# A change to a kernel

A Trainium2 kernel in raw Bass. Each change is traced through the code before it is run; then its result is given, and at the end why.

## The inputs

From the reference program:

~~~python
D_MODEL = 2048
BATCH = 1
SEQ = 256
DEPTH = 1
DEC_BATCH = 8
DEC_SEQ = 8
PAST_LEN = 2048
PAGE_SIZE = 128
HG_HEADS = 8
HG_DK = 128
HG_DV = 128
HG_WIDTH = HG_HEADS * HG_DV
HG_CHUNK = 64
DA_HEADS = 8
DA_DH = 64
DA_DV = 2 * DA_DH
DA_WIDTH = DA_HEADS * DA_DV
N_BUCKETS = 32
REL_MAX_DISTANCE = 128
Q_BLOCK = 128
D_FF = ((8 * D_MODEL // 3 + 255) // 256) * 256
RMS_EPS = 1e-6
NEG_INF = -1e30
_IN_SIZES = (HG_HEADS * HG_DK, HG_HEADS * HG_DK, HG_WIDTH, HG_WIDTH,
             2 * DA_HEADS * DA_DH, 2 * DA_HEADS * DA_DH, DA_WIDTH, D_MODEL, D_MODEL)
IN_SPLIT_POINTS = tuple(int(s) for s in np.cumsum(_IN_SIZES)[:-1])
N_IN = int(sum(_IN_SIZES))
kernel_name = 'hgrn2_diffattn_gated_hybrid_step'
_drawn_inputs = setup_inputs
def setup_inputs(seed: int = 0) -> dict:
    key = jax.random.key(seed)
    ks = jax.random.split(key, 26)
    n_pages = PAST_LEN // PAGE_SIZE
    n_used = DEC_BATCH * n_pages
    n_pool = n_used + max(1, n_used // 4)
    f32 = jnp.float32
    def nrm(k, shape, scale):
        return jax.random.normal(k, shape, f32) * scale
    def gain(k, shape):
        return 1.0 + 0.02 * jax.random.normal(k, shape, f32)
    page_table = jax.random.permutation(ks[5], n_pool)[:n_used].reshape(DEC_BATCH, n_pages).astype(jnp.int32)
    return {
        'x_prompt': nrm(ks[0], (BATCH, SEQ, D_MODEL), 1.0),
        'x_sample': nrm(ks[1], (DEC_BATCH, DEC_SEQ, D_MODEL), 1.0),
        'cache_k': nrm(ks[2], (DEPTH, n_pool, PAGE_SIZE, 2 * DA_HEADS, DA_DH), 1.0),
        'cache_v': nrm(ks[3], (DEPTH, n_pool, PAGE_SIZE, DA_HEADS, DA_DV), 1.0),
        'state_hgrn': nrm(ks[4], (DEPTH, DEC_BATCH, HG_HEADS, HG_DK, HG_DV), 0.5),
        'page_table': page_table,
        'norm_mix_pre': gain(ks[6], (DEPTH, D_MODEL)),
        'norm_mix_post': gain(ks[7], (DEPTH, D_MODEL)),
        'norm_ffn_pre': gain(ks[8], (DEPTH, D_MODEL)),
        'norm_ffn_post': gain(ks[9], (DEPTH, D_MODEL)),
        'w_in': nrm(ks[10], (DEPTH, D_MODEL, N_IN), D_MODEL ** -0.5),
        'hg_lb_logits': nrm(ks[11], (DEPTH + 1, HG_HEADS * HG_DK), 0.1),
        'hg_norm_w': gain(ks[12], (DEPTH, HG_DV)),
        'da_lambda_q1': nrm(ks[13], (DEPTH, DA_DH), 0.1),
        'da_lambda_k1': nrm(ks[14], (DEPTH, DA_DH), 0.1),
        'da_lambda_q2': nrm(ks[15], (DEPTH, DA_DH), 0.1),
        'da_lambda_k2': nrm(ks[16], (DEPTH, DA_DH), 0.1),
        'da_subln_w': gain(ks[17], (DEPTH, DA_DV)),
        'rel_bias_table': nrm(ks[18], (N_BUCKETS, 2 * DA_HEADS), 0.5),
        'w_branch_hg': nrm(ks[19], (DEPTH, HG_WIDTH, D_MODEL), HG_WIDTH ** -0.5),
        'w_branch_da': nrm(ks[20], (DEPTH, DA_WIDTH, D_MODEL), DA_WIDTH ** -0.5),
        'w_out': nrm(ks[21], (DEPTH, D_MODEL, D_MODEL), D_MODEL ** -0.5),
        'w_ffn_up': nrm(ks[22], (DEPTH, D_MODEL, 2 * D_FF), D_MODEL ** -0.5),
        'w_ffn_down': nrm(ks[23], (DEPTH, D_FF, D_MODEL), D_FF ** -0.5),
    }
def setup_inputs(seed=0):
    import zlib
    import numpy as np
    out = dict(_drawn_inputs(seed))
    spreads = {}
    factors = {'norm_mix_post': 3.429,
     'norm_ffn_pre': 3.44,
     'norm_ffn_post': 4.814,
     'hg_norm_w': 6.201,
     'da_subln_w': 4.38}
    for name, (base, spread) in spreads.items():
        noise = np.random.default_rng([zlib.crc32(name.encode()), seed]).standard_normal(out[name].shape)
        drawn = base * np.exp(spread * noise) if base else spread * noise
        out[name] = jnp.asarray(drawn.astype(out[name].dtype))
    for name, factor in factors.items():
        out[name] = (out[name] * factor).astype(out[name].dtype)
    return out
~~~

## The kernel

This version passes the check below. Parts that the changes do not touch are left out, as marked.

~~~python
from contextlib import ExitStack
import concourse.bass as bass
from concourse import mybir
ALU = mybir.AluOpType
ACT = mybir.ActivationFunctionType
AX_X = mybir.AxisListType.X
F32 = mybir.dt.float32
F32R = mybir.dt.float32r
I32 = mybir.dt.int32
P = 128
D_MODEL, D_FF = 2048, 5632
SEQ, NB, NQ = 256, 8, 8
T = SEQ + NB * NQ
HEADS, MAPS, DH, DV = 8, 16, 64, 128
PAGE, PAGES, POOL = 128, 16, 160
PAST = PAGE * PAGES
CHUNK, CHUNKS = 64, T // 64
# ... lines 18 to 20 left out
LAM_INIT = 0.2
# ... lines 22 to 25 left out
BIAS_L = 384
# ... lines 27 to 34 left out
LAST = NB - 1
# ... lines 36 to 39 left out
        self.use, self.ahead = {}, {}
# ... lines 41 to 66 left out
class Steps:
    def __init__(self, sem, names, lead=0):
        self.sem, self.names, self.lead, self.next = sem, names.split(), lead, 0
    def at(self, rnd, name):
        return len(self.names) * (rnd + self.lead) + self.names.index(name) + 1
    def begin(self):
        self.next = 0
    def done(self, ins, name):
        assert self.names[self.next] == name, (self.names[self.next], name)
        self.next += 1
        ins.then_inc(self.sem, 1)
    def last(self, rnd):
        return self.at(rnd, self.names[-1])
def build(nc, xT, ck, cv, st, pt, w_in, w_hg, w_da, w_out, w_up, w_dn, nrm, hgw, lbl, lamv,
          table, c_ident, c_scan, c_causal, c_own, c_pick, c_hot, c_coef,
          y_T, k_T, v_T, h_p, h_s):
    with ExitStack() as ctx:
        def sb(name, shape, dt=F32, where=None):
            return (where or ctx).enter_context(nc.sbuf_tensor(name, shape, dt))
        def sem(name):
            return ctx.enter_context(nc.semaphore(name))
# ... lines 88 to 92 left out
        ident = sb("ident", [P, P])
# ... lines 94 to 96 left out
        hg_w = sb("hg_w", [P, 2])
# ... lines 98 to 100 left out
        cf = sb("cf", [P, 1])
        neg_lam = sb("neg_lam", [P, 1])
        lam_s = sb("lam_s", [P, 8])
        pages = sb("pages", [1, NB * PAGES], I32)
        o_all = sb("o_all", [P, KT, T])
        o_hg, o_da = o_all[:, 0:HEADS, :], o_all[:, HEADS:, :]
        stage = [sb(f"stage{j}", [P, 4, T]) for j in range(2)]
        ps = ctx.enter_context(nc.psum_tensor("ps", [P, 8, 512], F32))
        at_ring = ExitStack()
        raw_all = sb("raw", [P, RING, 1024], F32, at_ring)
        raw = [raw_all[:, j, :] for j in range(RING)]
        at_in = ExitStack()
        x_hi = sb("x_hi", [P, KT, T], F32R, at_in)
        x_lo = sb("x_lo", [P, KT, T], F32R, at_in)
# ... lines 115 to 122 stand in the diff
        at_x = ExitStack()
        x_sq = [sb(f"x_sq{j}", [P, 2, T], F32, at_x) for j in range(3)]
        x_raw = sb("x_raw", [P, KT, T], F32, at_x)
        v_all = sb("v_all", [NB * NQ, HEADS * DV], F32, at_x)
# ... lines 127 to 133 left out
        at_r = ExitStack()
        mq, mk, mv = (sb(n, [P, T], F32, at_r) for n in ("mq", "mk", "mv"))
        s0 = sb("s0", [P, NB, DV], F32, at_r)
# ... lines 137 to 144 left out
        mxk = sb("mxk", [P, 6], F32, at_r)
        l_all = sb("l_all", [P, 2], F32, at_r)
        w_row = sb("w_row", [P, 1], F32, at_r)
        mx = sb("mx", [P, 4], F32, at_r)
# ... lines 149 to 155 stand in the diff
        kin = sb("kin", [P, T], F32, at_h)
        fg = sb("fg", [P, T], F32, at_h)
# ... lines 158 to 175 stand in the diff
        v_new = sb("v_new", [NQ, HEADS * DV], F32, at_mix)
        o_rows = sb("o_rows", [P, 2 * DV], F32, at_mix)
        o_second = sb("o_second", [P, HEADS, NQ], F32, at_mix)
        n_sq = sb("n_sq", [P, T + SEQ], F32, at_mix)
# ... lines 180 to 219 left out
        set_out = sem("set_out")
# ... lines 221 to 223 left out
        const_ready = sem("const_ready")
        x_landed = [sem(f"x_landed{q}") for q in range(8)]
        gain_landed = sem("gain_landed")
# ... lines 227 to 233 stand in the diff
        head_landed = sem("head_landed")
# ... lines 235 to 242 stand in the diff
        page_used = sem("page_used")
        mix_landed = sem("mix_landed")
        v_n_landed = sem("v_n_landed")
        k_pe = Steps(sem("k_pe"), "new s0 s1 s2 s3 ss", 1)
        k_act = Steps(sem("k_act"), "q silu g0 g1 g2 g3 p sq sh rt rt_da", 1)
        k_vec = Steps(sem("k_vec"), "new silu m0 m1 m2 near m3 mx nmx r w sl rs on og rs_da da", 1)
        v_pe = Steps(sem("v_pe"), "pt pn new ot", 1)
        v_act = Steps(sem("v_act"), "p0 pn o ot", 1)
        v_vec = Steps(sem("v_vec"), "p1 o", 1)
        q_zero = sem("q_zero")
        d_pe = Steps(sem("d_pe"), "ss")
        d_act = Steps(sem("d_act"), "h6 hh sq rt dh0 dh1")
        d_vec = Steps(sem("d_vec"), "l6 hl r n dl0 dl1")
        b_act = Steps(sem("b_act"), "e0 e1 e2 e3 hi0 hi1")
        b_vec = Steps(sem("b_vec"), "yh0 yh1 yd0 sum0 lo0 yd1 sum1 lo1")
        gate_landed = [sem(f"gate_landed{b}") for b in range(4)]
        x_back = sem("x_back")
        m_act = Steps(sem("m_act"), "c0 c1 c2 c3 sq")
        m_vec = Steps(sem("m_vec"), "part sum", 1)
        e_pe = Steps(sem("e_pe"), "ss rs")
        l_act = Steps(sem("l_act"), "q0 c0 q1 c1 q2 c2 q3 c3")
        l_vec = Steps(sem("l_vec"), "s0 s1 s2")
        e_act = Steps(sem("e_act"), "rt ha rs h0 h1 sq0 h2 h3 sq1 h4 h5 sq2 h6 h7 sq3 rt2")
        e_vec = Steps(sem("e_vec"), "rs na xa n0 x0 la l0 n1 x1 n2 x2 l1 n3 x3 l2 n4 x4 l3 n5 x5 l4"
                      " t0 n6 x6 l5 n7 x7 l6 t1 l7 t2 t3 sum rs2")
        e_pe2 = Steps(sem("e_pe2"), "ss")
        f_act = Steps(sem("f_act"), "e")
        f_vec = Steps(sem("f_vec"), "g gs u act")
        down_done = sem("down_done")
        g_act = Steps(sem("g_act"), "c0 c1 c2 c3 c4 c5 c6 c7 q0 q1 w")
        g_vec = Steps(sem("g_vec"), "p0 s0 p1 s1")
        t_act = Steps(sem("t_act"), "q0 w0 q1 w1 q2 w2 q3 w3 q4 w4 q5 w5 q6 w6 q7 w7")
        t_vec = Steps(sem("t_vec"), "s0 s1 s2 s3 s4 s5 s6")
        y_pe = Steps(sem("y_pe"), "ss rs p0 p1 p2 p3 p4")
        y_act = Steps(sem("y_act"), "rt y0 y1 y2 y3 y4")
        y_vec = Steps(sem("y_vec"), "rs n0 n1 n2 n3 n4 m5 y5 m6 y6 m7 y7 m8 y8")
# ... lines 279 to 283 left out
        def load(sp, r, slot, src, first=False):
            if not first:
                sp.wait_ge(lo_ready, r - RAW + 1)
            sp.dma_start(raw[slot][:, :], src).then_inc(raw_landed[slot], 16)
        def split_hi(act, r, slot, use, first=False):
# ... lines 289 to 291 left out
            act.activation(w_hi[slot % HALVES][:, :], raw[slot][:, :], ACT.Copy).then_inc(hi_ready, 1)
# ... lines 293 to 297 left out
        def first_hi(act, r, slot, use):
# ... lines 299 to 301 left out
            act.activation(w_hi[slot % HALVES][:, :], raw[slot][:, :], ACT.Copy).then_inc(hi_ready, 1)
# ... lines 303 to 308 left out
        def round_hi(act, r, kind, q):
# ... lines 310 to 312 left out
            act.activation(w_hi[q % HALVES][:, :], raw[ring_of(r).slot[kind, q]][:, :], ACT.Copy).then_inc(hi_ready, 1)
# ... lines 314 to 326 left out
        def products(pe, r, slot, xh, xl, bank, q, nq, free, by_bank=True):
# ... lines 328 to 337 left out
            for m in range(4):
# ... lines 339 to 341 left out
                for c in range(2):
                    first, last = q == 0 and c == 0, q == nq - 1 and c == 1
# ... lines 344 to 367 left out
        def in_products(pe, r, q, free, bank=0):
            products(pe, r, q, lambda c: x_hi[:, 2 * q + c, :], lambda c: x_lo[:, 2 * q + c, :], bank, q, 8, free)
        NT = [(0, P), (P, P), (2 * P, CHUNK)]
        ROOT_AT = [(0, 0), (1, 0), (0, 1)]
        def token_sums(pe, c, src, bank, at, **flags):
            b, col = ROOT_AT[c]
            for j in range(NT[c][1] // 32):
                t0 = NT[c][0] + 32 * j
# ... lines 376 to 404 left out
        def head_loads(pool, h):
            pool.wait_ge(h_pe.sem, h_pe.at(h - 1, "vk"))
            pool.wait_ge(h_vec.sem, h_vec.at(h - 1, "nmax"))
            for dst, tile in ((mq, DQT), (mk, DKT), (mv, DVT)):
                pool.dma_start(dst[:, :], uT[bass.ds(tile + h, 1)].rearrange("a p t -> (a p) t")).then_inc(head_landed, 16)
# ... lines 410 to 413 left out
        def state_load(pool, h):
            pool.wait_ge(h_vec.sem, h_vec.at(h, "nmax"))
            pool.dma_start(s0[:, :, :], st.rearrange("b h p v -> h p b v")[
                bass.ds(h, 1)].rearrange("a p b v -> (a p) b v")).then_inc(s0_landed, 16)
        def read_set(dve, s, to, stored, bank=0):
            dve.wait_ge(stage_free, stored)
            for m in range(4):
                bank_ready(dve, s, m, 8 * s + 8)
                dve.tensor_tensor(stage[to][:, m, :], ps[:, bank + m, 0:T], rs_all[:, :], ALU.mult).then_inc(set_out, 1)
        def hg_set(h):
            return FIRST - 1 + 2 * h
        def gate_set(g):
            return FIRST + 2 * g
        def act_head(act, q, h):
            x = stage[0]
            if q == 1:
                h_act.begin()
                act.wait_ge(set_out, 4 * hg_set(h) + 2)
                act.wait_ge(h_pool.sem, h_pool.last(h - 1))
                h_act.done(act.activation(kin[:, :], x[:, 1, :], ACT.Sigmoid), "ef")
            if q == 2:
                act.wait_ge(h_pe.sem, h_pe.at(h, "vk"))
                h_act.done(act.activation(v_tok[:, :, :], ps[:, 6, 0:2 * P].rearrange("p (c d) -> p c d", c=2),
                                          ACT.Copy), "tok")
                act.wait_ge(h_vec.sem, h_vec.at(h, "kin"))
                h_act.done(act.activation(lg[:, :], fg[:, :], ACT.Ln), "lg")
# ... lines 440 to 446 stand in the diff
                    for b, (c0, c1) in enumerate(((0, P), (P, 3 * P))):
                        k = 2 * m + b
                        ins = act.activation(s_at[:, m, c0:c1], s_at[:, m, c0:c1], ACT.Exp,
                                             bias=nmx[:, k:k + 1], accum_out=sm[:, k:k + 1])
# ... lines 451 to 474 stand in the diff
                dve.wait_ge(h_vec.sem, h_vec.at(h, name))
# ... lines 476 to 481 stand in the diff
                h_vec.done(dve.tensor_scalar(kin[:, :], fg[:, :], -1.0, 1.0, ALU.mult, ALU.add), "kin")
                dve.wait_ge(h_pe.sem, h_pe.at(h, "scores"))
                for m in range(2):
# ... lines 485 to 494 left out
                h_vec.done(dve.tensor_scalar(nmx[:, :], mx[:, :], -1.0, None, ALU.mult), "nmax")
            if q == 2:
                dve.wait_ge(h_act.sem, h_act.at(h, "lg"))
                chain(dve.tensor_tensor_scan(G[:, :], scan_keep[:, :], lg[:, :], 0.0, ALU.mult, ALU.add), "G")
                for t0, k, n in ((0, SEQ // CHUNK, CHUNK), (SEQ, NB, NQ)):
                    g = G[:, t0:t0 + k * n].rearrange("p (k n) -> p k n", n=n)
                    ins = dve.tensor_tensor(lg[:, t0:t0 + k * n].rearrange("p (k n) -> p k n", n=n),
                                            g[:, :, n - 1:n].broadcast_to([P, k, n]), g, ALU.subtract)
                h_vec.done(ins, "Gd")
# ... lines 504 to 511 stand in the diff
                chain(dve.tensor_scalar(rc[:, 2:4], rc[:, 2:4], neg_lam[:, 0:1], None, ALU.mult), "rcl")
                spans = ((0, P), (P, 3 * P))
                for b, (c0, c1) in enumerate(spans):
# ... lines 515 to 520 left out
            def new_state(b, bank):
                for k in range(4 * b, 4 * b + 4):
                    last = SEQ + NQ * k + NQ - 1
                    ins = dve.scalar_tensor_tensor(s0[:, k, :], s0[:, k, :], eG[:, last:last + 1],
# ... lines 525 to 547 stand in the diff
                                           ps[:, 4, 0:T]), "o")
            if q == 10:
                dve.wait_ge(h_pe.sem, h_pe.at(h, "ds_s"))
# ... lines 551 to 563 stand in the diff
                pe.wait_ge(head_landed, HEAD_LOADS * (h + 1))
                pe.wait_ge(v_vec.sem, v_vec.last(h - 1))
                for m in range(2):
                    own_q, own_k = mq[DH * m:DH * m + DH, :], mk[DH * m:DH * m + DH, :]
                    pe.matmul(ps[:, 4 + m, 0:P], own_q[:, 0:P], own_k[:, 0:P], start=True, stop=True)
                    ins = pe.matmul(ps[:, 4 + m, P:3 * P], own_q[:, P:SEQ], own_k[:, 0:SEQ], start=True, stop=True)
                h_pe.done(ins, "scores")
                for j in range(2):
                    ins = pe.transpose(ps[:, 6, j * P:(j + 1) * P], mv[:, j * P:(j + 1) * P], ident[:, :])
# ... lines 573 to 624 stand in the diff
            pool.wait_ge(set_out, 4 * s + 4)
            pool.dma_start(uT[bass.ds(tile, 4)].rearrange("c p t -> p c t"), stage[at][:, :, :]).then_inc(u_stored, 16)
        HEAD_STORES = 16 * 2
        def pool_head(pool, h):
# ... lines 629 to 635 stand in the diff
            if ahead is None:
                return
            back, kind, q = ahead
            rnd = r + back
# ... lines 640 to 647 left out
        def sync_round(sp, r):
            ring, page_of = ring_of(r), {}
            for kind, q in ring.slot:
                slot = ring.slot[kind, q]
                if kind in "KV":
# ... lines 653 to 655 left out
                    src = (ck if kind == "K" else cv)[bass.ds(page, 1)].rearrange("a p n -> (a p) n")
                else:
                    src = (branch_w(0, q) if kind == "D" and isinstance(r, int) and r == LAST
                           else w_granule(w_in, q, gate_set(r) if kind == "A" else hg_set(r + 1)))
                freed(sp, r, ring.ahead[kind, q])
                sp.dma_start(raw[slot][:, :], src).then_inc(raw_landed[slot], 16)
        def act_pages(act, r, what):
            if what == "q":
# ... lines 664 to 666 left out
                for m in range(2):
                    own = slice(DH * m, DH * m + DH)
# ... lines 669 to 682 left out
            elif what == "sq":
                act.wait_ge(h_vec.sem, h_vec.at(r, "o"))
# ... lines 685 to 694 left out
            elif what == "silu":
                act.wait_ge(set_out, 4 * hg_set(r) + 4)
                k_act.done(act.activation(n_e[:, :], stage[0][:, 3, :], ACT.Sigmoid), "silu")
            elif what == "p0":
                act.wait_ge(v_pe.sem, v_pe.at(r, "pt"))
# ... lines 700 to 712 left out
        def vec_pages(dve, r, what):
            def chain(ins, name):
                k_vec.done(ins, name)
                dve.wait_ge(k_vec.sem, k_vec.at(r, name))
# ... lines 717 to 739 left out
                dve.wait_ge(v_pe.sem, v_pe.at(r, "pt"))
# ... lines 741 to 1014 left out
        def act_pair(act, i):
            for k in range(8 if i == 0 else 0, 16):
# ... lines 1017 to 1021 left out
                if i == 0 and k == 8:
                    act_gate_in(act, 0, 0)
                    for b in range(2):
                        act.wait_ge(d_vec.sem, d_vec.at(0, "n"))
                        d_act.done(act.activation(in_halves(br_hi[1][:, half[b], :]), by_parity(o_da[:, half[b], :]), ACT.Copy,
                                                  scale=1.0 - LAM_INIT), f"dh{b}")
# ... lines 1028 to 1033 left out
        def act_samples(act):
# ... lines 1035 to 1039 left out
            d_act.done(act.activation(s_smp.rearrange("p (b t) -> p b t", b=4), ps[:, 0:4, T:T + P], ACT.Sqrt,
                                      scale=1.0 / DV, bias=eps_c[:, 0:1]), "rt")
# ... lines 1042 to 1174 left out
        def pe_last_set(pe):
# ... lines 1176 to 1179 left out
            for m in range(4):
                for q in qs:
                    wh = w_hi[q % HALVES][:, :].rearrange("p (c m k) -> p c m k", c=2, m=4)
                    wl = w_lo[q % HALVES][:, :].rearrange("p (c m k) -> p c m k", c=2, m=4)
                    for c in range(2):
                        k, last = 2 * q + c, q == 7 and c == 1
# ... lines 1186 to 1207 left out
        def act_hidden(act, j, at=0):
# ... lines 1209 to 1223 left out
        def vec_hidden(dve, j, at=0):
# ... lines 1225 to 1242 left out
        def vec_ffn_squares(dve, part):
            def add(a, b, name):
# ... lines 1245 to 1275 left out
        def pe_first_hidden(pe):
# ... lines 1277 to 1287 left out
            for i, (q, part) in enumerate(FIRST_UP):
# ... lines 1289 to 1291 left out
                    pe.wait_ge(e_act.sem, e_act.at(0, "rs"))
# ... lines 1293 to 1299 left out
                if i == GATE_END:
                    pe.wait_ge(e_vec.sem, e_vec.at(0, "sum"))
                    for e in range(2):
                        own = slice(T // 2 * e, T // 2 * e + T // 2)
# ... lines 1304 to 1309 left out
        def down(eng, do, end=None):
            for pas in range(2):
                def one(k, q, i, do):
# ... lines 1313 to 1452 left out
        def vec_rest(dve):
# ... lines 1454 to 1465 left out
            def chain(ins, name, st=e_vec):
                st.done(ins, name)
                dve.wait_ge(st.sem, st.at(0, name))
# ... lines 1469 to 1471 left out
            dve.wait_ge(e_pe.sem, e_pe.at(0, "rs"))
# ... lines 1473 to 1491 left out
            dve.wait_ge(e_act.sem, e_act.at(0, "rs"))
# ... lines 1493 to 1531 left out
            dve.wait_ge(y_pe.sem, y_pe.at(0, "rs"))
# ... lines 1533 to 1543 left out
        def pe_rest(pe):
# ... lines 1545 to 1555 left out
            pe.wait_ge(e_vec.sem, e_vec.at(0, "rs"))
# ... lines 1557 to 1561 left out
            def down_granule(pas, k, r, slot, use, q):
# ... lines 1563 to 1565 left out
                for m in range(8):
# ... lines 1567 to 1571 left out
                    add = dict(start=False, stop=q > 3, skip_group_check=q > 3)
# ... lines 1573 to 1578 left out
            def down_end(pas, k, r, slot, use, q):
# ... lines 1580 to 1582 left out
                for m in range(8):
                    c = slice(P * m, P * m + P)
                    for back in range(MERGED - 1, -1, -1):
                        at = (slot - back) % HALVES
                        xh, xl = paired(hid_hi[at][:, :]), paired(hid_lo[at][:, :])
                        add = dict(start=False, stop=True, skip_group_check=True)
# ... lines 1589 to 1606 left out
            pe.wait_ge(y_vec.sem, y_vec.at(0, "rs"))
            y_pe.done(spread_roots(pe, 0), "rs")
            pe.matmul(ps[:, 3, 0:T], ident[:, :], o_all[:, 3, :], start=True, stop=True)
            for b in range(len(Y_BANKS)):
# ... lines 1611 to 1617 left out
                for g in range(Y_PARTS[b][1] - Y_PARTS[b][0]):
                    ins = pe.matmul(ps[:, Y_BANKS[b] + g, 0:T], ident[:, :], ffn[:, 2 * b + g, :], start=False, stop=True,
                                    skip_group_check=True)
# ... lines 1621 to 1642 left out
        def _(act):
            for steps in (h_act, k_act, v_act):
                act.sem_inc(steps.sem, len(steps.names))
            act.wait_ge(u_vec.sem, u_vec.at(0, "ones"))
            act.activation(lam_s[:, 6:7], eps_c[:, 0:1], ACT.Copy)
            act.wait_ge(gain_landed, 16)
            for q in range(8):
# ... lines 1650 to 1654 left out
                if q > 2:
                    act.wait_ge(u_vec.sem, u_vec.at(0, f"a{q - 2}"))
                u_act.done(act.activation(x_sq[q and 1 + q % 2][:, :, :], x_raw[:, 2 * q:2 * q + 2, :], ACT.Square), f"s{q}")
                if q == 6:
                    act.wait_ge(u_vec.sem, u_vec.at(0, "lb_d"))
                    u_act.done(act.activation(lb_t[:, 3:5, :], lb_t[:, 3:5, :], ACT.Exp), "lb_e")
                    act.wait_ge(u_vec.sem, u_vec.at(0, "lam_d"))
# ... lines 1662 to 1672 left out
            for n in range(SETS_U - 1, FIRST):
# ... lines 1674 to 1676 left out
                act.activation(v_all[:, 512 * v:512 * v + 512], ps[0:NB * NQ, 4 + v, :], ACT.Copy).then_inc(new_v_kept, 1)
# ... lines 1678 to 1685 left out
        def _(dve):
            def chain(ins, name):
                u_vec.done(ins, name)
                dve.wait_ge(u_vec.sem, u_vec.at(0, name))
# ... lines 1690 to 1703 left out
                u_vec.done(dve.tensor_reduce(lam_s[:, 0:2], lam_p[:, :, :], AX_X, ALU.add), "lam_d")
            def lower_bounds_end():
                dve.wait_ge(u_act.sem, u_act.at(0, "lam_e"))
                chain(dve.tensor_tensor(lb_t[:, 5, :], lb_t[:, 3, :], lb_t[:, 4, :], ALU.add), "lb_s")
# ... lines 1708 to 1714 stand in the diff
                chain(dve.scalar_tensor_tensor(cf[:, :], lam_s[:, 5:6], coef[:, 1:2], coef[:, 0:1],
                                               ALU.mult, ALU.add), "cf")
            for q in range(8):
# ... lines 1718 to 1730 left out
            u_vec.done(dve.tensor_copy(bias_vec[:, :], ps[0:MAPS, 6, 0:BIAS_L]), "bias_vec")
            lower_bounds_end()
            for q in range(AHEAD):
# ... lines 1734 to 1739 stand in the diff
                    if q == max(first, 2):
                        read_set(dve, n - 1, at, n, bank)
                    split_lo(dve, 8 * n + q, q)
# ... lines 1743 to 1754 left out
        def _(pe):
            for steps in (h_pe, k_pe, v_pe):
                pe.sem_inc(steps.sem, len(steps.names))
            def plain(n, v=None):
                for q in range(8):
                    in_products(pe, 8 * n + q, q, lambda m: pe.wait_ge(set_out, 4 * n + m - 3))
                    if q == 3 and v is not None:
                        pe.wait_ge(set_out, 4 * n)
# ... lines 1763 to 1765 left out
            pe.wait_ge(u_vec.sem, u_vec.at(0, "ones"))
            keep_going(pe, 13)
            for q in range(8):
                entry_products(pe, q)
                if q == 6:
                    pe.wait_ge(const_landed, CONSTS)
                    pe.wait_ge(u_vec.sem, u_vec.at(0, "tab"))
                    u_pe.done(pe.matmul(ps[0:MAPS, 6, 0:BIAS_L], tab[:, :], hot[:, :], start=True, stop=True), "bias")
            pe.wait_ge(u_vec.sem, u_vec.at(0, "sum"))
            u_pe.done(pe.matmul(ps[:, 7, 0:T], ones[:, :], x_sum[:, :], start=True, stop=True), "ss")
            def second_set_free(m):
                if m == 2:
                    pe.wait_ge(u_vec.sem, u_vec.at(0, "bias_vec"))
# ... lines 1779 to 1782 left out
            for q in range(8):
                in_products(pe, 16 + q, q, lambda m: pe.wait_ge(set_out, m + 1))
# ... lines 1785 to 1794 left out
        def _(pool):
            pool.sem_inc(h_pool.sem, 1)
            pool.sem_inc(stage_free, 2)
# ... lines 1798 to 1804 stand in the diff
                if n == 1:
                    pool.wait_ge(u_vec.sem, u_vec.at(0, "bias_vec"))
                    pool.dma_start(bias_rows, bias_vec[:, :].unsqueeze(1).broadcast_to([MAPS, P, BIAS_L])).then_inc(bias_stored, 16)
                pool.wait_ge(u_stored, 16 * n + 16)
                pool.sem_inc(stage_free, 1)
            for dst, tile in ((q_all, DQT), (k_all, DKT)):
                pool.dma_start(dst[:, :, :], uT[tile:tile + 8].rearrange("c p t -> p c t")[:, :, SEQ:T]).then_inc(mix_landed, 16)
            pool.wait_ge(bias_stored, 16)
            head_loads(pool, 0)
            rows = [[P * BIAS_L, MAPS]]
            pool.dma_start(near[:, :], bass.AP(bias_rows.tensor, P - 1, rows + [[BIAS_L - 1, NQ], [1, NEAR]])).then_inc(mix_landed, 16)
            pool.dma_start(far[:, :], bass.AP(bias_rows.tensor, 0, rows + [[BIAS_L, NQ], [1, 2]])).then_inc(mix_landed, 16)
# ... lines 1817 to 1819 left out
            for dst, tile in ((k_T, DKT), (v_T, DVT)):
                pool.dma_start(dst.rearrange("c p t -> (c p) t"), uT[tile:tile + 8].rearrange("c p t -> (c p) t")).then_inc(copied, 16)
# ... lines 1822 to 1832 left out
def kernel(**inputs):
# ... lines 1834 to 1839 left out
    def blocks(w):
# ... lines 1841 to 1844 left out
    both = [t.reshape(2, HEADS, DH).transpose(1, 0, 2).reshape(-1) for t in (dq, dk)]
    hg = np.stack([t.reshape(HEADS, P) for t in (hq, hf, hi, ho)], 1).reshape(-1)
    gate = np.stack([t.reshape(4, 512) for t in (gh, gd)], 1).reshape(-1)
    turns = np.stack([gate.reshape(NB, 512), np.roll(hg.reshape(HEADS, 512), -1, 0)], 1).reshape(-1)[:-512]
    columns = np.concatenate(both + [dv, hg[:512], turns])
    scan = np.ones((P, T), np.float32)
# ... lines 1851 to 1871 stand in the diff
    arrays = {
        "xT": np.concatenate([a["x_prompt"][0], a["x_sample"].reshape(NB * NQ, D_MODEL)]).T.reshape(KT, P, T),
        "ck": a["cache_k"][0].reshape(POOL, PAGE, 2, HEADS, DH).transpose(0, 2, 4, 3, 1).reshape(POOL, P, HEADS * PAGE),
# ... lines 1875 to 1880 left out
        "hgw": np.stack([a["hg_norm_w"][0], a["da_subln_w"][0]], 1),
        "lbl": np.stack([cols(v) for v in a["hg_lb_logits"]], 1),
        "lamv": np.stack([a[f"da_lambda_{k}"][0] for k in ("q1", "k1", "q2", "k2")])[None],
# ... lines 1884 to 1890 stand in the diff
            "h_s": (NB, HEADS, P, DV)}
    nc = bacc.Bacc("TRN2", target_bir_lowering=False, num_devices=1)
    arrays = {k: np.ascontiguousarray(v) for k, v in arrays.items()}
# ... lines 1894 to 1904 left out
~~~

## The check

Each version is built for the chip and then run in the instruction-level simulator with its race detector on. The run must end, and the outputs must be finite and agree with the reference within bounds. A version can fail by a data race, a semaphore race, a deadlock, NaN or inf, wrong values, a read of memory that it has not written, or a refusal by the build. The simulator fills memory that was never written with NaN and refuses most reads of bytes that still belong to an earlier tile.

## Change 1, to the kernel above

~~~diff
--- before.py
+++ after.py
@@ -115,8 +115,7 @@
         scan_keep = sb("scan_keep", [P, T], F32, at_in)
         rs_all = sb("rs_all", [P, T], F32, at_in)
         causal = sb("causal", [P, T], I32, at_in)
-        own = sb("own", [CHUNK, NB // 2], F32, at_in)
-        pick = sb("pick", [P, 32], F32, at_in)
+        own = sb("own", [P, NB // 2], F32, at_in)
         lb_t = sb("lb_t", [P, 8, HEADS], F32, at_in)
         lb, omlb = lb_t[:, 6, :], lb_t[:, 7, :]
         aT = sb("aT", [P, T], F32, at_in)
@@ -149,7 +148,11 @@
         nmx = sb("nmx", [P, 4], F32, at_r)
         sm = sb("sm", [P, 4], F32, at_r)
         rc = sb("rc", [P, 4], F32, at_r)
-        state = sb("state", [P, 4, DV], F32, at_r)
+        state = sb("state", [P, 2, DV], F32, at_r)
+        s_mid = sb("s_mid", [P, DV], F32, at_r)
+        q_pad = sb("q_pad", [P, 4, 3 * NQ], F32, at_r)
+        i_smp = sb("i_smp", [P, 4, 2, 2 * NQ], F32, at_r)
+        kd_smp = sb("kd_smp", [P, 4, 2, 2 * NQ], F32, at_r)
         s_all = sb("s_all", [P, PAST + NQ], F32, at_r)
         n_e = sb("n_e", [P, T], F32, at_r)
         at_h = ExitStack()
@@ -158,18 +161,21 @@
         lg = fg
         G = sb("G", [P, T], F32, at_h)
         eG = sb("eG", [P, T], F32, at_h)
-        kg = sb("kg", [P, T], F32, at_h)
         kd = fg
-        qg = sb("qg", [P, T], F32, at_h)
+        qg_all = sb("qg_all", [P, T + CHUNK], F32, at_h)
+        qg = qg_all[:, 0:T]
         v_tok = sb("v_tok", [P, 2, P], F32, at_h)
         i_tok = sb("i_tok", [P, 3, DV], F32, at_h)
         kd_tok = sb("kd_tok", [P, 3, P], F32, at_h)
-        o_s0 = sb("o_s0", [P, 2, DV], F32, at_h)
-        i_own = sb("i_own", [CHUNK, NB // 2, DV], F32, at_h)
+        i_own = sb("i_own", [P, NB // 2, DV], F32, at_h)
         s_at = sb("s_at", [P, 2, 3 * P], F32, at_h)
         pd2 = sb("pd2", [P, 3 * P], F32, at_h)
         pd = sb("pd", [P, 3 * P], F32, at_h)
         pdt = pd2.rearrange("p (c k) -> p c k", c=3)
+        e_neg = pd2[:, 0:T]
+        kg = sb("kg", [P, 4 * P], F32, at_h)
+        KG_AT = {0: 0, 1: 128, 2: 192, 3: 320}
+        KG_PAIR, KG_SMP = {1: 64, 3: 256}, 384
         at_h.close()
         at_mix = ExitStack()
         p_keys = sb("p_keys", [P, PAGES, P], F32, at_mix)
@@ -227,7 +233,7 @@
         u_pe = Steps(sem("u_pe"), "bias ss")
         u_act = Steps(sem("u_act"), "h0 s0 h1 s1 h2 s2 h3 s3 h4 s4 h5 s5 h6 s6 lb_e lam_e h7 s7 root")
         u_vec = Steps(sem("u_vec"), "ones tab l0 l1 a1 l2 a2 l3 a3 l4 a4 l5 a5 lb_max lb_d lam_p lam_d l6 a6 l7 a7 sum bias_vec"
-                      " lb_s lb_r lb omlb aT lam1 lam2 neg cf rs")
+                      " lb_s lb_r lb omlb lam1 lam2 neg cf rs")
         copied = sem("copied")
         bias_stored = sem("bias_stored")
         new_v_turned, new_v_kept, new_v_stored = sem("new_v_turned"), sem("new_v_kept"), sem("new_v_stored")
@@ -235,8 +241,8 @@
         HEAD_LOADS = 16 * 5
         s0_landed = sem("s0_landed")
         h_pe = Steps(sem("h_pe"), "scores vk i_t kd_t a ds o_s0 pd_t pv o ds_s", 1)
-        h_act = Steps(sem("h_act"), "ef tok lg eG p i_tok kd_tok pdt o_s0 o_att", 1)
-        h_vec = Steps(sem("h_vec"), "fg kin s max nmax G Gd qkd rc rcl pd2 pd own aT st1 st2 st3 st4 o s_new", 1)
+        h_act = Steps(sem("h_act"), "ef tok lg eG p i_tok kd_tok pdt i_smp o_att", 1)
+        h_vec = Steps(sem("h_vec"), "i_smp fg kin s max nmax G Gd qk qkd rc rcl pd2 pd aT st1 mid st2 own o s_new", 1)
         passed = sem("passed")
         h_pool = Steps(sem("h_pool"), "stored", 1)
         head_stored = sem("head_stored")
@@ -440,7 +446,7 @@
             if q == 3:
                 act.wait_ge(h_vec.sem, h_vec.at(h, "Gd"))
                 act.activation(eG[:, :], G[:, :], ACT.Exp)
-                act.activation(kg[:, :], G[:, :], ACT.Exp, scale=-1.0)
+                act.activation(e_neg, G[:, :], ACT.Exp, scale=-1.0)
                 h_act.done(act.activation(kd[:, :], lg[:, :], ACT.Exp), "eG")
                 act.wait_ge(h_vec.sem, h_vec.at(h, "nmax"))
                 for m in range(2):
@@ -451,24 +457,28 @@
                 h_act.done(ins, "p")
             if q == 4:
                 act.wait_ge(h_pe.sem, h_pe.at(h, "i_t"))
-                h_act.done(by_token(act, i_tok, 6), "i_tok")
+                h_act.done(by_token(act, i_tok, 6, 2), "i_tok")
             if q == 5:
                 act.wait_ge(h_pe.sem, h_pe.at(h, "kd_t"))
-                h_act.done(by_token(act, kd_tok, 4), "kd_tok")
+                h_act.done(by_token(act, kd_tok, 4, 3), "kd_tok")
             if q == 6:
                 act.wait_ge(h_pe.sem, h_pe.at(h, "pd_t"))
                 h_act.done(act.activation(pdt[:, :, :], ps[:, 5, 0:3 * P].rearrange("p (c d) -> p c d", c=3),
                                           ACT.Copy), "pdt")
-                act.wait_ge(h_vec.sem, h_vec.at(h, "st4"))
-                h_act.done(act.activation(o_s0[:, :, :], ps[:, 6, 2 * DV:4 * DV].rearrange("p (g d) -> p g d", g=2),
-                                          ACT.Copy), "o_s0")
+                act.wait_ge(h_pe.sem, h_pe.at(h, "o_s0"))
+                h_act.done(act.activation(i_tok[:, 2, :], ps[:, 6, 2 * P:3 * P], ACT.Copy), "i_smp")
             if q == 7:
                 act.wait_ge(h_pe.sem, h_pe.at(h, "pv"))
                 h_act.done(act.activation(o_da[:, bass.ds(h, 1), 0:SEQ].rearrange("p a t -> p (a t)"),
                                           ps[:, 6, 0:SEQ], ACT.Copy), "o_att")
-        def by_token(act, dst, bank):
-            act.activation(dst[:, 0:2, :], ps[:, bank, 0:2 * P].rearrange("p (c d) -> p c d", c=2), ACT.Copy)
-            return act.activation(dst[0:CHUNK, 2, :], ps[0:CHUNK, bank, 2 * P:3 * P], ACT.Copy)
+        def by_token(act, dst, bank, blocks):
+            return act.activation(dst[:, 0:blocks, :], ps[:, bank, 0:blocks * P].rearrange("p (c d) -> p c d", c=blocks),
+                                  ACT.Copy)
+        kg_smp = kg[:, KG_SMP:].rearrange("p (j s t) -> p j s t", j=4, s=2)
+        def by_chunks(tokens):
+            return tokens[:, 0:SEQ].rearrange("p (b s t) -> p b s t", b=2, s=2)
+        def by_four(tokens):
+            return tokens[:, SEQ:T].rearrange("p (j t) -> p j t", j=4)
         def vec_head(dve, q, h):
             def chain(ins, name):
                 h_vec.done(ins, name)
@@ -476,6 +486,8 @@
             x = stage[0]
             if q == 1:
                 h_vec.begin()
+                dve.wait_ge(set_out, 4 * hg_set(h) + 3)
+                h_vec.done(dve.tensor_copy(i_smp[:, :, 1, :], by_four(x[:, 2, :])), "i_smp")
                 dve.wait_ge(h_act.sem, h_act.at(h, "ef"))
                 chain(dve.tensor_scalar(fg[:, :], kin[:, :], omlb[:, bass.ds(h, 1)], lb[:, bass.ds(h, 1)],
                                         ALU.mult, ALU.add), "fg")
@@ -504,8 +516,22 @@
             if q == 3:
                 dve.wait_ge(h_act.sem, h_act.at(h, "eG"))
                 dve.tensor_tensor(qg[:, :], x[:, 0, :], eG[:, :], ALU.mult)
-                dve.tensor_tensor(kg[:, :], kg[:, :], kin[:, :], ALU.mult)
-                h_vec.done(dve.tensor_tensor(kd[:, :], kd[:, :], kin[:, :], ALU.mult), "qkd")
+                four = kg[:, 0:6 * CHUNK].rearrange("p (b s t) -> p b s t", b=2, s=3)[:, :, 0:3:2, :]
+                dve.tensor_tensor(four, by_chunks(e_neg), by_chunks(kin), ALU.mult)
+                dve.tensor_tensor(kg_smp[:, :, 1, :], by_four(e_neg), by_four(kin), ALU.mult)
+                dve.tensor_tensor(kd_smp[:, :, 1, :], by_four(kd), by_four(kin), ALU.mult)
+                chain(dve.tensor_tensor(kd[:, 0:SEQ], kd[:, 0:SEQ], kin[:, 0:SEQ], ALU.mult), "qk")
+                for c in (0, 2):
+                    own_end, next_end = (eG[:, CHUNK * k + CHUNK - 1:CHUNK * k + CHUNK] for k in (c, c + 1))
+                    at, pair = KG_AT[c], KG_PAIR[c + 1]
+                    dve.tensor_scalar(kg[:, pair:pair + CHUNK], kg[:, at:at + CHUNK], own_end, None, ALU.mult)
+                    now = slice(CHUNK * c, CHUNK * c + CHUNK)
+                    dve.tensor_scalar(kd[:, now], kd[:, now], next_end, None, ALU.mult)
+                dve.tensor_scalar(qg_all[:, T:], qg[:, 3 * CHUNK:SEQ], eG[:, 3 * CHUNK - 1:3 * CHUNK], None, ALU.mult)
+                q_smp = qg[:, SEQ:T].rearrange("p (j g t) -> p j g t", g=2, t=NQ)
+                q_at = q_pad[:, :, :]
+                q_two = bass.AP(q_at.tensor, q_at.offset, [list(q_at.ap[0]), [3 * NQ, 4], [2 * NQ, 2], [1, NQ]])
+                h_vec.done(dve.tensor_copy(q_two, q_smp), "qkd")
             if q == 4:
                 dve.wait_ge(h_act.sem, h_act.at(h, "p"))
                 chain(dve.reciprocal(rc[:, :], sm[:, :]), "rc")
@@ -525,23 +551,20 @@
                                                    ps[:, bank, k % 4 * DV:(k % 4 + 1) * DV], ALU.mult, ALU.add)
                 return ins
             if q == 5:
-                dve.wait_ge(h_act.sem, h_act.at(h, "i_tok"))
-                h_vec.done(dve.tensor_tensor(
-                    i_own[:, :, :], i_tok[0:CHUNK, 2:3, :].broadcast_to([CHUNK, NB // 2, DV]),
-                    own[:, :].unsqueeze(2).broadcast_to([CHUNK, NB // 2, DV]), ALU.mult), "own")
                 dve.wait_ge(h_pe.sem, h_pe.at(h, "a"))
                 dve.sem_inc(passed, 1)
-                dve.copy_predicated(aT[:, 0:SEQ], causal[:, 0:SEQ], ps[:, 5, 0:SEQ])
-                h_vec.done(dve.copy_predicated(aT[0:CHUNK, SEQ:T], causal[0:CHUNK, SEQ:T], ps[0:CHUNK, 5, SEQ:T]), "aT")
+                h_vec.done(dve.copy_predicated(aT[:, :], causal[:, :], ps[:, 5, 0:T]), "aT")
             if q == 6:
-                dve.wait_ge(h_pe.sem, h_pe.at(h, "o_s0"))
+                third, fourth = (eG[:, CHUNK * c + CHUNK - 1:CHUNK * c + CHUNK] for c in (2, 3))
+                dve.wait_ge(h_pe.sem, h_pe.at(h, "ds"))
                 chain(dve.tensor_copy(state[:, 0, :], ps[:, 4, 0:DV]), "st1")
-                for c in range(1, 4):
-                    last = CHUNK * c + CHUNK - 1
-                    at = c // 2 * DV
-                    ins = dve.scalar_tensor_tensor(state[:, c, :], state[:, c - 1, :], eG[:, last:last + 1],
-                                                   ps[:, 4 + 2 * (c % 2), at:at + DV], ALU.mult, ALU.add)
-                    chain(ins, f"st{c + 1}")
+                chain(dve.tensor_scalar(s_mid[:, :], state[:, 0, :], third, None, ALU.mult), "mid")
+                h_vec.done(dve.scalar_tensor_tensor(state[:, 1, :], s_mid[:, :], fourth, ps[:, 4, DV:2 * DV],
+                                                    ALU.mult, ALU.add), "st2")
+                dve.wait_ge(h_act.sem, h_act.at(h, "i_smp"))
+                h_vec.done(dve.tensor_tensor(
+                    i_own[:, :, :], i_tok[:, 2:3, :].broadcast_to([P, NB // 2, DV]),
+                    own[:, :].unsqueeze(2).broadcast_to([P, NB // 2, DV]), ALU.mult), "own")
             if q == 9:
                 dve.wait_ge(h_pe.sem, h_pe.at(h, "o"))
                 h_vec.done(dve.tensor_copy(o_hg[:, bass.ds(h, 1), :].rearrange("p a t -> p (a t)"),
@@ -551,13 +574,12 @@
                 new_state(0, 6)
                 h_vec.done(new_state(1, 5), "s_new")
         def pe_head(pe, q, h):
-            x, seq = stage[0], range(SEQ // CHUNK)
+            x = stage[0]
             span = [slice(CHUNK * c, CHUNK * (c + 1)) for c in range(CHUNKS)]
-            rows = [slice(CHUNK * (c % 2), CHUNK * (c % 2) + CHUNK) for c in seq]
-            def to_tokens(src, bank):
+            def to_tokens(src, samples, bank):
                 pe.sem_inc(passed, 1)
-                for j, (t0, n) in enumerate(NT):
-                    ins = pe.transpose(ps[0:n, bank, j * P:(j + 1) * P], src[:, t0:t0 + n], ident[:, :])
+                for j, tokens in enumerate((src[:, 0:P], src[:, P:SEQ], samples.rearrange("p j s t -> p (j s t)"))):
+                    ins = pe.transpose(ps[:, bank, j * P:(j + 1) * P], tokens, ident[:, :])
                 return ins
             if q == 0:
                 h_pe.begin()
@@ -573,52 +595,51 @@
                 h_pe.done(ins, "vk")
             if q == 1:
                 pe.wait_ge(set_out, 4 * hg_set(h) + 3)
+                pe.wait_ge(h_vec.sem, h_vec.at(h, "i_smp"))
                 pe.wait_ge(h_act.sem, h_act.at(h, "tok"))
-                h_pe.done(to_tokens(x[:, 2, :], 6), "i_t")
+                h_pe.done(to_tokens(x[:, 2, :], i_smp[:, :, :, :], 6), "i_t")
             if q == 3:
                 pe.wait_ge(h_vec.sem, h_vec.at(h, "qkd"))
-                h_pe.done(to_tokens(kd, 4), "kd_t")
-                for t0, n in NT:
-                    ins = pe.matmul(ps[0:n, 5, t0:t0 + n], kg[:, t0:t0 + n], qg[:, t0:t0 + n], start=True, stop=True)
-                h_pe.done(ins, "a")
+                h_pe.done(to_tokens(kd, kd_smp[:, :, :, :], 4), "kd_t")
+                for c in (0, 2):
+                    pe.matmul(ps[0:CHUNK, 5, span[c]], kg[:, KG_AT[c]:KG_AT[c] + CHUNK], qg[:, span[c]], start=True, stop=True)
+                for c in (1, 3):
+                    pe.matmul(ps[:, 5, span[c]], kg[:, KG_PAIR[c]:KG_PAIR[c] + P], qg[:, span[c]], start=True, stop=True)
+                h_pe.done(pe.matmul(ps[:, 5, SEQ:T], kg[:, KG_SMP:KG_SMP + P], qg[:, SEQ:T], start=True, stop=True), "a")
             if q == 4:
                 pe.wait_ge(h_act.sem, h_act.at(h, "kd_tok"))
-                for c in seq:
-                    at = c // 2 * DV
-                    ins = pe.matmul(ps[:, 4 + 2 * (c % 2), at:at + DV], kd_tok[rows[c], c // 2, :],
-                                    i_tok[rows[c], c // 2, :], start=True, stop=True)
+                for k in range(2):
+                    ins = pe.matmul(ps[:, 4, k * DV:(k + 1) * DV], kd_tok[:, k, :], i_tok[:, k, :], start=True, stop=True)
                 h_pe.done(ins, "ds")
                 pe.wait_ge(s0_landed, 16 * h + 16)
-                for b in range(NB):
-                    g, j = b // 4, b % 4
-                    t0, at = SEQ + 32 * g, (2 + g) * DV
-                    ins = pe.matmul(ps[32 * j:32 * j + 32, 6, at:at + DV], qg[:, t0:t0 + 32], s0[:, b, :],
-                                    start=True, stop=True)
+                for g in range(2):
+                    for j in range(4):
+                        ins = pe.matmul(ps[32 * j:32 * j + 16, 6, 2 * P:3 * P], q_pad[:, j, NQ * g:NQ * g + 16],
+                                        s0[:, 2 * j + g, :], start=g == 0, stop=g == 1)
                 h_pe.done(ins, "o_s0")
                 pe.wait_ge(h_vec.sem, h_vec.at(h, "aT"))
                 for j in range(3):
                     ins = pe.transpose(ps[:, 5, j * P:(j + 1) * P], pd[:, j * P:(j + 1) * P], ident[:, :])
                 h_pe.done(ins, "pd_t")
             if q == 5:
-                pe.wait_ge(h_act.sem, h_act.at(h, "o_s0"))
+                pe.wait_ge(h_act.sem, h_act.at(h, "pdt"))
                 pe.matmul(ps[:, 6, 0:P], v_tok[:, 0, :], pdt[:, 0, :], start=True, stop=True)
                 pe.matmul(ps[:, 6, P:2 * P], v_tok[:, 0, :], pdt[:, 1, :], start=True, stop=False)
                 h_pe.done(pe.matmul(ps[:, 6, P:2 * P], v_tok[:, 1, :], pdt[:, 2, :], start=False, stop=True), "pv")
             if q == 6:
-                for j, (t0, n) in enumerate(NT):
-                    pe.matmul(ps[:, 4, t0:t0 + n], i_tok[0:n, j, :], aT[0:n, t0:t0 + n], start=True, stop=True)
-                    for c in ((1,), (2, 3), ())[j]:
-                        pe.matmul(ps[:, 4, span[c]], state[:, c - 1, :], qg[:, span[c]], start=False, stop=True,
-                                  skip_group_check=True)
-                for g in range(2):
-                    t0 = SEQ + 32 * g
-                    ins = pe.matmul(ps[:, 4, t0:t0 + 32], o_s0[:, g, :], pick[:, :], start=False, stop=True,
-                                    skip_group_check=True)
-                h_pe.done(ins, "o")
+                pe.wait_ge(h_vec.sem, h_vec.at(h, "st2"))
+                pe.wait_ge(h_act.sem, h_act.at(h, "i_smp"))
+                pe.matmul(ps[:, 4, 0:P], i_tok[:, 0, :], aT[:, 0:P], start=True, stop=True)
+                pe.matmul(ps[:, 4, P:SEQ], i_tok[:, 1, :], aT[:, P:SEQ], start=True, stop=False)
+                third = qg_all[:, 2 * CHUNK:3 * CHUNK]
+                later = bass.AP(third.tensor, third.offset, [list(third.ap[0]), [T - 2 * CHUNK, 2], [1, CHUNK]])
+                pe.matmul(ps[:, 4, P:SEQ], state[:, 0, :], later, start=False, stop=True)
+                h_pe.done(pe.matmul(ps[:, 4, SEQ:T], i_tok[:, 2, :], aT[:, SEQ:T], start=True, stop=True), "o")
             if q == 7:
                 pe.wait_ge(h_act.sem, h_act.at(h, "o_att"))
+                pe.wait_ge(h_vec.sem, h_vec.at(h, "own"))
                 for b in range(2):
-                    t = slice(32 * b, 32 * b + 32)
+                    t = slice(CHUNK * b, CHUNK * b + CHUNK)
                     ins = pe.matmul(ps[:, 6 - b, :], kd_tok[t, 2, :], i_own[t, :, :], start=True, stop=True)
                 h_pe.done(ins, "ds_s")
         def store_set(pool, s, at, tile):
@@ -629,7 +650,7 @@
             one = bass.ds(h, 1)
             pool.wait_ge(h_vec.sem, h_vec.at(h, "s_new"))
             pool.sem_inc(passed, 1)
-            pool.dma_start(h_p[one].rearrange("a p v -> (a p) v"), state[:, 3, :]).then_inc(head_stored, 16)
+            pool.dma_start(h_p[one].rearrange("a p v -> (a p) v"), state[:, 1, :]).then_inc(head_stored, 16)
             pool.dma_start(h_s.rearrange("b h p v -> h p b v")[one].rearrange("a p b v -> (a p) b v"),
                            s0[:, :, :]).then_inc(head_stored, 16)
         def freed(eng, r, ahead):
@@ -1708,7 +1729,6 @@
                 chain(dve.reciprocal(lb_t[:, 5, :], lb_t[:, 5, :]), "lb_r")
                 chain(dve.tensor_tensor(lb, lb_t[:, 3, :], lb_t[:, 5, :], ALU.mult), "lb")
                 u_vec.done(dve.tensor_scalar(omlb, lb, -1.0, 1.0, ALU.mult, ALU.add), "omlb")
-                u_vec.done(dve.memset(aT[:, :], 0.0), "aT")
                 chain(dve.tensor_tensor(lam_s[:, 4:5], lam_s[:, 2:3], lam_s[:, 3:4], ALU.subtract), "lam1")
                 chain(dve.tensor_scalar(lam_s[:, 5:6], lam_s[:, 4:5], LAM_INIT, None, ALU.add), "lam2")
                 u_vec.done(dve.tensor_scalar(neg_lam[:, :], lam_s[:, 5:6], -1.0, None, ALU.mult), "neg")
@@ -1734,6 +1754,8 @@
                 split_lo(dve, 8 + q, q)
             dve.wait_ge(u_act.sem, u_act.at(0, "root"))
             chain(dve.reciprocal(rs_all[:, :], rs_all[:, :]), "rs")
+            for padded in (q_pad[:, :, :], i_smp[:, :, 0, :], kd_smp[:, :, 0, :], kg_smp[:, :, 0, :]):
+                dve.memset(padded, 0.0)
             dve.memset(q_rows[:, :, :], 0.0).then_inc(q_zero, 1)
             def set_lo(n, at, first=0, bank=0):
                 for q in range(first, 8):
@@ -1798,7 +1820,7 @@
             pool.wait_ge(x_landed[2], 16)
             for dst, src in ((lb_t[:, 0:2, :], lbl), (lam_in[:], lamv.broadcast_to([P, 4, DH])), (coef[:], c_coef),
                              (ident[:], c_ident), (hot[:], c_hot), (tab[0:32, :], table), (scan_keep[:], c_scan),
-                             (causal[:], c_causal), (own[:], c_own), (pick[:], c_pick), (hg_w[:], hgw), (pages[:], pt)):
+                             (causal[:], c_causal), (own[:], c_own), (aT[:], c_pick), (hg_w[:], hgw), (pages[:], pt)):
                 pool.dma_start(dst, src).then_inc(const_landed, 16)
             for n in range(SETS_U):
                 store_set(pool, n, n % 2, 4 * n)
@@ -1851,21 +1873,21 @@
     scan[:, 0:SEQ:CHUNK] = 0
     scan[:, SEQ::NQ] = 0
     i = np.arange(CHUNK)
-    tri = (i[:, None] <= i[None, :]).astype(np.int32)
-    same = (i[:, None] // NQ == i[None, :] // NQ).astype(np.int32)
+    row = np.arange(P)
+    token = row // 32 * 16 + row % 32 - 16
     causal = np.zeros((P, T), np.int32)
-    for c in range(SEQ // CHUNK):
-        t0 = c % 2 * CHUNK
-        causal[t0:t0 + CHUNK, CHUNK * c:CHUNK * c + CHUNK] = tri
-    causal[0:CHUNK, SEQ:T] = tri * same
+    for t0 in range(0, SEQ, P):
+        causal[:, t0:t0 + P] = row[:, None] <= row[None, :]
+    causal[:, SEQ:T] = ((row % 32 >= 16)[:, None] & (token[:, None] // NQ == i[None, :] // NQ)
+                        & (token[:, None] <= i[None, :]))
     hot = np.zeros((33, BIAS_L), np.float32)
     for j in range(BIAS_L):
         dist = 255 - j
         hot[32 if dist < 0 else bucket(dist), j] = 1
-    pick = np.zeros((P, 32), np.float32)
-    for b in range(4):
-        for t in range(NQ):
-            pick[32 * b + NQ * b + t, NQ * b + t] = 1
+    pick = np.zeros((P, T), np.float32)
+    for t in range(CHUNK):
+        pick[t // 16 * 32 + t % 16, SEQ + t] = 1
+    own = (row % 32 >= 16)[:, None] & (row[:, None] // 32 % 2 * 2 + row[:, None] % 16 // NQ == np.arange(NB // 2)[None, :])
     coef = np.zeros((P, 2), np.float32)
     second = np.arange(P) // NQ % 2 == 1
     coef[~second, 0], coef[second, 1] = 1, -1
@@ -1884,7 +1906,7 @@
         "table": a["rel_bias_table"].reshape(32, 2, HEADS).transpose(0, 2, 1).reshape(32, MAPS),
         "c_ident": np.eye(P, dtype=np.float32), "c_scan": scan,
         "c_causal": causal,
-        "c_own": (i[:, None] // NQ % 4 == np.arange(NB // 2)[None, :]).astype(np.float32),
+        "c_own": own.astype(np.float32),
         "c_pick": pick, "c_hot": hot, "c_coef": coef,
     }
     outs = {"y_T": (KT, P, T), "k_T": (HEADS, P, T), "v_T": (HEADS, DV, T), "h_p": (HEADS, P, DV),
~~~

### Trace

1. Inventory, in diff order.
 - `own` grows to [P,4]; `pick` goes as a buffer.
 - `state` shrinks to 2 slots; `s_mid`, `q_pad`, `i_smp`, `kd_smp` join `at_r`.
 - In `at_h`: `qg_all` [P,384], `i_own` [P,4,128], `e_neg` over `pd2`, `kg` [P,512] moved last, `o_s0` gone.
 - Step lists of `u_vec`, `h_act`, `h_vec` change.
 - ACT: exp(-G) into `e_neg`; `by_token` takes full blocks; q6 reads bank 6 cols 256:384 into `i_tok[:, 2, :]`.
 - DVE: `i_smp` at q1, kg/kd/q_pad at q3, a two-slot state at q6, `own` at q6.
 - PE: transposes, scores, ds, o_s0, pv, o, ds_s over banks 4, 5, 6.
 - Pool stores `state[:, 1, :]` and loads `c_pick` into `aT`; DVE zeroes the pads; the host builds new masks.

2. Step lists. DVE order is i_smp, fg, kin, s, max, nmax, G, Gd, qk, qkd, rc, rcl, pd2, pd, aT, st1, mid, st2, own, o, s_new, equal to the string. ACT has pdt, then i_smp, then o_att, as listed. `u_vec` loses both "aT" and its `done`. The constants remain twelve DMAs. Counts close.

3. kg layout. `four` has blocks of 3x64 and takes s=0 and s=2, so chunks sit at 0, 128, 192, 320, equal to `KG_AT`. Pair copies land at 64 and 256, each next to chunk 1 (128) and chunk 3 (320). Chunk 1 scores use kg[64:192]: chunk 0 keys scaled by eG[63], then its own keys. The mask `row <= row` over 128 then admits all of chunk 0. Chunks 0 and 2 write only rows 0:64; the full predicated copy also reads rows 64:128 of those columns. Those bytes were written by "scores" (`ps[:, 5, 0:P]` and P:3P), and the mask there is 0. This closes.

4. State. `kd` of chunk 0 is multiplied by eG[127], so one K=128 matmul gives the state after chunk 1. Slot 1 is slot 0 times eG[191] times eG[255] plus the second pair. For the output, `later` starts at 128 with step 320-128=192, hence columns 128 and 320. Column 320 onward holds q of chunk 3 times eG[191]. Start on `i_tok[:, 1]` and stop on `state[:, 0]` cover the same 128 columns. Values agree.

5. Samples. `i_smp` columns 32j+16+t hold token 16j+t, matching `token`. `q_pad` holds q of batch 2j at 0:8, zeros at 8:16, and batch 2j+1 at 16:24. Slices 0:16 and 8:24 put batch 2j on rows 0:8 and batch 2j+1 on rows 8:16. Does a start on quadrant j=3 clear the bits of j=0 before its g=1 matmul? The Trainium skill's PSUM page says the clear covers the bank times only the quadrants written, so no. Rows 32j+16..31 keep the transposed input, since a clear touches bits and not data. `aT` keeps `pick` on rows with row%32<16, because the mask is 0 there. `own` for row 32j+16+t is j%2*2+t//8, right for four batches per half.

6. Same-engine order at q3. `chain(..., "qk")` waits before the scalings read `kg`, `kd` and `qg`. ACT writes `e_neg` over `pdt` only after its own wait on `pv` of the previous head; DVE writes `pd2` after the qk wait. In `own`, `i_tok[:, 2]` is awaited through i_smp. No open read here.

7. Pads and shared space. The zeroing follows the "root" wait, and ACT has issued h7 and s7 before root. The prologue memset of `kg_smp` is in `at_h`, whose space `at_mix` reuses. From the `at_h` base, kg starts at byte 18944; the printed mix buffers reach 8192+4096+1024+256+2304=15872. Some `at_mix` lines and the page steps' waits are left out, so their ordering cannot be settled.

8. Bank 4. kd_t is read by ACT before "kd_tok"; PE waits on that before ds. DVE reads ds at q6, and PE waits on "st2" before writing o. Ordered. Bank 5: PE waits on "aT" before pd_t, and ACT reads pd_t before "pdt". ds_s in bank 5 comes after the o_att wait. Ordered.

9. Bank 6. i_t is copied for two blocks under "i_tok"; o_s0 comes after kd_tok, later on ACT. Then ACT at q6 runs: wait pd_t, copy bank 5, increment "pdt", wait o_s0, and `act.activation(i_tok[:, 2, :], ps[:, 6, 2 * P:3 * P]` which increments "i_smp". PE at q5 now has `pe.wait_ge(h_act.sem, h_act.at(h, "pdt"))` and then writes `ps[:, 6, 0:P]`. Can this write start while ACT still reads bank 6? With 10 ACT steps and lead 1, at h=0 "pdt" is 18 and "i_smp" is 19. PE passes at 18, while the read that makes 19 is only about to run.

10. Does another edge close it? The o_s0 wait on ACT is already met, since PE completed o_s0 before pd_t. PE's next wait on "i_smp" stands at q6, after pv. The old line waited for "o_s0", the ACT read of this same bank, before pv. Columns 256:384 against 0:256 share no bytes, but 384 fp32 fit in one 2 KiB bank and both cover all four quadrants. The PSUM page says a TensorE write with a ScalarE access in one bank and quadrant collides even at disjoint columns. PE is released exactly as ACT moves to the bank 6 read, in every head.

11. The final ds_s write to bank 6 waits on o_att, which follows i_smp on ACT, so only pv is exposed. No NaN source or wait cycle appears: DVE's "own" needs ACT i_smp, which needs o_s0 from PE at q4.

12. The arithmetic, masks and counters hold. The fault found is the missing order between PE's pv writes and ACT's i_smp read in bank 6, expected to be met at the first head as a bank conflict. The remaining doubt is whether the checker acts on disjoint columns of one bank, and the unprinted shared-space waits.

Verdict before the run: it fails with a data race (chance of passing: 34 in 100).

### Result

The version failed with a data race.

~~~text
PsumBankConflict: PSUM bank conflict (core 0): PE WRITE(ps) and the earlier Activation READ(ps) both use PSUM bank 6, partitions 0-31, and nothing orders them: the earlier instruction is Activation instruction #113 and engine PE is only synchronized with Activation instructions through #112.
Prior Instruction I-2150 : ACT Activation wait:S[h_pe]>=R[Activation_tmp_2147] out=[dt.float32@i_tok_set+256:[[384, 128], [1, 128]]] in=[dt.float32@ps_set+3328:[[4096, 128], [1, 128]], 0, 1, 0] func=ActivationFunctionType.Copy  update:S[h_act]++1
Current Instruction I-6550 :  PE Matmult wait:S[h_act]>=R[PE_tmp_6547] out=[dt.float32@ps_set+3072:[[4096, 128], [1, 128]]] in=[dt.float32@pd2_set:[[384, 128], [1, 128]], dt.float32@v_tok_set:[[256, 128], [1, 128]]] start_tensor_calc=True stop_tensor_calc=True tile_size=(128, 128) tile_position=(0, 0) 
~~~

## Trying a fix

Steps 9 and 10 found it: Activation #113 is the bank 6 read counted as "i_smp", while PE, released by "pdt", is synchronized only through #112. The "pv" block must wait for "i_smp", which follows "pdt" in `h_act` and so covers both.

~~~diff
--- before.py
+++ after.py
@@ -623,5 +623,5 @@
                 h_pe.done(ins, "pd_t")
             if q == 5:
-                pe.wait_ge(h_act.sem, h_act.at(h, "pdt"))
+                pe.wait_ge(h_act.sem, h_act.at(h, "i_smp"))
                 pe.matmul(ps[:, 6, 0:P], v_tok[:, 0, :], pdt[:, 0, :], start=True, stop=True)
                 pe.matmul(ps[:, 6, P:2 * P], v_tok[:, 0, :], pdt[:, 1, :], start=True, stop=False)
~~~

The "pv" matmuls now start only after the ACT read of `ps[:, 6, 2 * P:3 * P]` has completed, in every head. No cycle arises, because that read needs only "pd_t" and "o_s0", both issued by PE in its block 4. No count or space total changes. The remaining risk is a later fault that the first one hid, chiefly in the space that `at_h` shares with the `at_mix` buffers. Chance of passing: 83 in 100.

The patched version passed the check.

The run confirms that waiting for "i_smp" before "pv" orders the bank 6 accesses and builds no wait cycle; the patched version was not run on a chip. It is a cure. It gives up only the overlap of "pv" with that ACT copy, which share a bank. The later `pe.wait_ge(h_act.sem, h_act.at(h, "i_smp"))` before "o" is now redundant but harmless. The space that `at_h` shares with the `at_mix` buffers drew no objection.

## Why change 1 failed

The deciding rule is on the PSUM page of the Trainium skill: a TensorE write and a ScalarE read in one bank and quadrant collide even at disjoint columns. Before the change, PE's wait on "o_s0" covered the old ACT read of that bank. By that page a chip raises `PSUM_COLLISION` and the colliding read mostly returns wrong data, which here would spoil `i_tok[:, 2, :]` if the two overlap.

The trace in hindsight. The forecast before the first run was right. Steps 9 and 10 decided it, and they hold: "pdt" at 18 against "i_smp" at 19 in head 0, no other edge, and one bank shared by disjoint columns.

The result settles the doubt in step 12: the checker does act on disjoint columns of one bank. Step 7 rested partly on left-out `at_mix` lines; its 18944 and 15872 bytes agree with a recount.

To carry over. When a change moves an ACT read of PSUM or renames the step that PE waits for, count the semaphore value of the last read in that bank against the value PE awaits before its next write there. A wait on a later step of the same engine covers the read too, and so does a chain of waits through another engine. Count by bank and quadrant, since disjoint columns do not help.
